# A change to a kernel

A Trainium2 kernel in Tile. Each change is traced through the code before it is run; then its result is given, and at the end why.

## The inputs

From the reference program:

~~~python
D_MODEL = 1024
BATCH = 1
SEQ = 4096
DEPTH = 2
DEC_BATCH = 1
DEC_SEQ = 64
PAST_LEN = 256
CHUNK = 64
N_A = DEPTH // 2
N_B = DEPTH - N_A
D_CONV = D_MODEL
CONV_WIDTH = 31
N_HEADS = 16
N_KV_HEADS = 2
GROUP = N_HEADS // N_KV_HEADS
HEAD_DIM = 64
ATTN_DIM = N_HEADS * HEAD_DIM
KV_DIM = N_KV_HEADS * HEAD_DIM
WINDOW = 128
WINDOW_CHUNKS = WINDOW // CHUNK
EPS = 1e-6
NEG_INF = -1e30
kernel_name = 'streaming_conformer_swa_sink_yoco'
_drawn_inputs = setup_inputs
def setup_inputs(seed: int = 0) -> dict:
    key = jax.random.key(seed)
    ks = jax.random.split(key, 24)
    f32 = jnp.float32
    def nrm(k, shape, scale):
        return jax.random.normal(k, shape, f32) * scale
    rows = min(WINDOW, PAST_LEN)
    return {
        'x_prompt': nrm(ks[0], (BATCH, SEQ, D_MODEL), 1.0),
        'x_sample': nrm(ks[1], (DEC_BATCH, DEC_SEQ, D_MODEL), 1.0),
        'state_conv': nrm(ks[2], (N_A, DEC_BATCH, CONV_WIDTH - 1, D_CONV), 0.5),
        'cache_k': nrm(ks[3], (DEC_BATCH, rows, N_KV_HEADS, HEAD_DIM), 1.0),
        'cache_v': nrm(ks[4], (DEC_BATCH, rows, N_KV_HEADS, HEAD_DIM), 1.0),
        'a_pre_g': 1.0 + nrm(ks[5], (N_A, D_MODEL), 0.05),
        'a_w_in': nrm(ks[6], (N_A, D_MODEL, 3 * D_CONV), D_MODEL ** -0.5),
        'a_b_in': nrm(ks[7], (N_A, 3 * D_CONV), 0.02),
        'a_w_dw': nrm(ks[8], (N_A, CONV_WIDTH, D_CONV), CONV_WIDTH ** -0.5),
        'a_b_dw': nrm(ks[9], (N_A, D_CONV), 0.02),
        'a_ln_g': 1.0 + nrm(ks[10], (N_A, D_CONV), 0.05),
        'a_ln_b': nrm(ks[11], (N_A, D_CONV), 0.02),
        'a_w_out': nrm(ks[12], (N_A, D_CONV, D_MODEL), D_CONV ** -0.5),
        'a_b_out': nrm(ks[13], (N_A, D_MODEL), 0.02),
        'a_post_g': 1.0 + nrm(ks[14], (N_A, D_MODEL), 0.05),
        'kv_g': 1.0 + nrm(ks[15], (D_MODEL,), 0.05),
        'w_kv': nrm(ks[16], (D_MODEL, 2 * KV_DIM), D_MODEL ** -0.5),
        'b_pre_g': 1.0 + nrm(ks[17], (N_B, D_MODEL), 0.05),
        'b_w_in': nrm(ks[18], (N_B, D_MODEL, 2 * ATTN_DIM), D_MODEL ** -0.5),
        'b_sinks': nrm(ks[19], (N_B, N_HEADS), 0.5),
        'b_w_out': nrm(ks[20], (N_B, ATTN_DIM, D_MODEL), ATTN_DIM ** -0.5),
        'b_post_g': 1.0 + nrm(ks[21], (N_B, D_MODEL), 0.05),
    }
def setup_inputs(seed=0):
    import zlib
    import numpy as np
    out = dict(_drawn_inputs(seed))
    spreads = {}
    factors = {'a_ln_b': 2.735, 'b_sinks': 3.232}
    for name, (base, spread) in spreads.items():
        noise = np.random.default_rng([zlib.crc32(name.encode()), seed]).standard_normal(out[name].shape)
        drawn = base * np.exp(spread * noise) if base else spread * noise
        out[name] = __import__('jax').numpy.asarray(drawn.astype(out[name].dtype))
    for name, factor in factors.items():
        out[name] = (out[name] * factor).astype(out[name].dtype)
    return out
~~~

## The kernel

This version passes the check below. Parts that the changes do not touch are left out, as marked.

~~~python
from collections import deque
from contextlib import ExitStack
import numpy as np
import concourse.bass as bass
import concourse.tile as tile
from concourse import mybir
from concourse.masks import make_identity
from concourse._compat import with_exitstack
F16 = mybir.dt.float16
F32 = mybir.dt.float32
AF = mybir.ActivationFunctionType
ALU = mybir.AluOpType
PSUM = bass.MemoryType.PSUM
DRAM = bass.MemoryType.DRAM
P = 128
D = 1024
KB = D // P
G4 = P // 4
GF = D // 4
W31 = 31
HALO = W31 - 1
CH = 64
# ... lines 23 to 26 left out
SX = 16.0
SW = 64.0
SP = SX * SW
SQ = 4.0
SN = 512.0
TA = 512
TB = 256
KH = KB // 2
# ... lines 35 to 47 stand in the diff
    ("load", 6), ("loadg", 2), ("var", 3), ("sum1", 5), ("gate", 1), ("low", 1), ("center", 4), ("yadd", -1),
    ("silu", 2), ("sum2", 4), ("half0", 0), ("bcast", 3), ("yout", -1), ("mean", 5), ("half1", 0),
)
EARLY_D = 5.0
TAIL_D = 0.5
TAIL_P = 5.2
EARLY_P = 10.0
# ... lines 55 to 57 left out
R_DW, R_DWB, R_LG, R_LB, R_BIN, R_HIST = 0, 31, 32, 33, 34, 37
NROW = R_HIST + HALO
@with_exitstack
def tile_streaming_conformer(
    ctx: ExitStack,
# ... lines 63 to 65 left out
):
# ... lines 67 to 70 left out
    y_p, y_s = y_p[0], y_s[0]
    SEQ = x_p.shape[0]
    NS = x_s.shape[0]
    NT = SEQ + NS
    cpool = ctx.enter_context(tc.tile_pool(name="const", bufs=1))
    wpool = ctx.enter_context(tc.tile_pool(name="weights", bufs=1))
    dpool = ctx.enter_context(tc.tile_pool(name="scratch", bufs=1, space=DRAM))
# ... lines 78 to 85 stand in the diff
        out = []
        t = 0
        for n in sizes:
            out.append((t, n, x_p, y_p, t, False))
            t += n
        assert t == SEQ
        return out, (SEQ, NS, x_s, y_s, 0, True)
# ... lines 93 to 98 left out
    c_scr = dpool.tile([KB, P, NT], F32, name="c_scr")
    g_scr = dpool.tile([KB, P, NT], F32, name="g_scr")
    u_scr = dpool.tile([KB, P, HALO + CH], F32, name="u_scr")
    x1_scr = dpool.tile([NT, D], F32, name="x1_scr")
    def slot(shape, dt, name):
        return wpool.tile(shape, dt, tag="w", name=name, bufs=NSLOT)
    class Weight:
        def __init__(self, name):
            self.t = [[slot([P, 2, KH, HN], F16, f"{name}_{k}{n}") for n in range(2)] for k in range(2)]
        def at(self, z, kb, c0, cn):
            return self.t[kb // KH][c0 // HN][:, z, kb % KH, c0 % HN : c0 % HN + cn]
    class Narrow:
        def __init__(self, name):
            self.t = slot([P, 2, KB, 2 * P], F16, name)
        def at(self, z, kb, c0, cn):
            return self.t[:, z, kb, c0 : c0 + cn]
    w_a = Weight("w_a")
    w_gl = Weight("w_gl")
    w_gt = Weight("w_gt")
    def split_weight(dst, src, st, kbs, c0, cn, dc0, gain, pool_hi=False, now=True, quads=False):
# ... lines 119 to 127 left out
        def split():
            for i, kb in enumerate(kbs):
                hi = dst.at(0, kb, dc0, cn)
                lo = dst.at(1, kb, dc0, cn)
                sc = SW if gain is None else gsc[:, gain, kb : kb + 1]
# ... lines 133 to 172 left out
    def transpose_x(xh, n, hi, lo, half, name):
        ps = pst.tile([P, 4, P], F32, tag="tr", name=f"pst_{name}_{half}")
        for k in range(4):
            kb = half * 4 + k
            nc.tensor.transpose(ps[:, k, :n], xh[:n, kb * P : (kb + 1) * P], ident[:n, :n])
        nc.scalar.copy(hi, ps[:, :, :n])
        nc.vector.tensor_tensor(out=lo, in0=ps[:, :, :n], in1=hi, op=ALU.subtract)
    main_w = ExitStack()
    wk = ctx.enter_context(tc.tile_pool(name="wk", bufs=1))
    tn = ctx.enter_context(tc.tile_pool(name="tiny", bufs=1))
    sm = main_w.enter_context(tc.tile_pool(name="sm", bufs=2))
    ones = sm.tile([P, P], F32, tag="ones", name="ones", bufs=1)
    nc.gpsimd.memset(ones, 1.0 / D)
    pt = sm.tile([P, KB, NROW], F32, tag="pt", name="pt", bufs=1)
    wdw = pt[:, :, R_DW : R_DW + W31]
    def big(shape, dt, name):
        return wk.tile(shape, dt, tag="big", name=name, bufs=6)
    def quad(shape, dt, name):
        return wk.tile(shape, dt, tag="quad", name=name, bufs=8)
    ltiles = [(i * P, P, x_p, i * P) for i in range(SEQ // P)]
    ltiles.append((SEQ, NS, x_s, 0))
    def column_sum(src, n, name):
        s4 = sm.tile([P, 4, P], F32, tag="s4", name=f"s4_{name}", bufs=2)
# ... lines 196 to 199 left out
    L = [dict(t=t) for t in ltiles]
    def ln_load(ti):
        t0, n, _, _ = L[ti]["t"]
        L[ti]["c"] = c = quad([P, KB, P], F32, f"c_{ti}")
        nc.sync.dma_start(out=c[:, :, :n], in_=c_scr[:, :, t0 : t0 + n].rearrange("k p t -> p k t"))
    def ln_loadg(ti):
        t0, n, _, _ = L[ti]["t"]
# ... lines 207 to 244 left out
    def ln_silu(ti):
# ... lines 246 to 251 left out
        for kb in range(KB):
            nc.scalar.activation(
                c[:, kb, :n], c[:, kb, :n], AF.Silu,
                scale=pt[:, kb, R_LG : R_LG + 1], bias=pt[:, kb, R_LB : R_LB + 1],
# ... lines 256 to 275 left out
    la_fns = dict(
        load=ln_load, loadg=ln_loadg, center=ln_center, silu=ln_silu, sum2=ln_sum2, var=ln_var, gate=ln_gate,
# ... lines 278 to 281 left out
    def pl_tile(tag, name):
        if rowv["early"] is None:
            return rowv["pool"].tile([P, D], F32, tag=tag, name=name)
# ... lines 285 to 293 left out
    def out_half(h):
        def run(ti):
            t0, n, xsrc, s0 = L[ti]["t"]
            hl = L[ti]["hl"]
            if h == 0:
                L[ti]["x"] = x = pl_tile("x", f"xr_{ti}")
                nc.sync.dma_start(out=x[:n], in_=xsrc[s0 : s0 + n, :])
            wts = [(hl[:, 0, kb, :n], hl[:, 1, kb, :n]) for kb in range(KB)]
            def mov(g):
                return [(w_oa.at(0, kb, g * HN, HN), w_oa.at(1, kb, g * HN, HN)) for kb in range(KB)]
            if n < P:
                if h == 0:
                    p0, p1 = ps_mm([P, 512], f"psy_{ti}_0"), ps_cv([P, 512], f"psy_{ti}_1")
                    mm3_pair(p0[:n], p1[n : 2 * n], wts, mov(0), mov(1))
# ... lines 308 to 314 stand in the diff
    def y_add(ti):
        n = L[ti]["t"][1]
        dst = L[ti]["dst"]
        ssq = tn.tile([P, 2], F32, tag="ssqy", name=f"sy_{ti}", bufs=4)
        for h in range(2):
            hs = slice(h * 512, h * 512 + 512)
            nc.vector.tensor_tensor(out=dst[h], in0=L[ti]["ps"][h], in1=rowv["bo"][:n, hs], op=ALU.add)
            nc.scalar.activation(
                L[ti]["hl"][:n, 0, 4 * h : 4 * h + 4], dst[h].rearrange("p (k t) -> p k t", k=4),
                AF.Square, scale=1.0 / SP, accum_out=ssq[:n, h : h + 1],
            )
        nc.gpsimd.tensor_tensor(out=ssq[:n, 0:1], in0=ssq[:n, 0:1], in1=ssq[:n, 1:2], op=ALU.add)
        L[ti]["r"] = rstd_of(tn, ssq[:n, 0:1], n, 1.0 / D, EPS, f"ry_{ti}")
        for h in range(2):
            hs = slice(h * 512, h * 512 + 512)
            nc.vector.tensor_tensor(out=dst[h], in0=dst[h], in1=rowv["pga"][:n, hs], op=ALU.mult)
    def y_out(ti):
        t0, n, _, _ = L[ti]["t"]
        x = L[ti]["x"]
        for h in range(2):
            hs = slice(h * 512, h * 512 + 512)
            nc.vector.scalar_tensor_tensor(
                out=x[:n, hs], in0=L[ti]["dst"][h], scalar=L[ti]["r"][:n, 0:1], in1=x[:n, hs],
                op0=ALU.mult, op1=ALU.add,
            )
        nc.sync.dma_start(out=x1_scr[t0 : t0 + n, :], in_=x[:n])
    def y_add_sb(ti):
        n = L[ti]["t"][1]
        L[ti]["y"] = y = pl_tile("y", f"y_{ti}")
        for h in range(2):
            hs = slice(h * 512, h * 512 + 512)
            nc.vector.tensor_tensor(out=y[:n, hs], in0=L[ti]["ps"][h], in1=rowv["bo"][:n, hs], op=ALU.add)
        junk = L[ti]["hl"][:n, 0]
        ssq = tn.tile([P, 1], F32, tag="ssqy", name=f"sy_{ti}", bufs=4)
        nc.scalar.activation(
            junk, y[:n].rearrange("p (k t) -> p k t", k=KB), AF.Square, scale=1.0 / SP, accum_out=ssq[:n]
        )
        L[ti]["r"] = rstd_of(tn, ssq[:n], n, 1.0 / D, EPS, f"ry_{ti}")
    def y_out_sb(ti):
        t0, n, _, _ = L[ti]["t"]
        y, x = L[ti]["y"], L[ti]["x"]
        nc.vector.scalar_tensor_tensor(
            out=y[:n], in0=y[:n], scalar=L[ti]["r"][:n, 0:1], in1=rowv["pga"][:n], op0=ALU.mult, op1=ALU.mult
        )
        nc.gpsimd.tensor_tensor(out=x[:n], in0=x[:n], in1=y[:n], op=ALU.add)
        nc.sync.dma_start(out=x1_scr[t0 : t0 + n, :], in_=x[:n])
    la_fns.update(
        half0=out_half(0), half1=out_half(1),
        yadd=lambda ti: (y_add_sb if ti < Y_SB else y_add)(ti),
        yout=lambda ti: (y_out_sb if ti < Y_SB else y_out)(ti),
# ... lines 365 to 370 stand in the diff
        sizes = [TA] * (SEQ // TA)
        bl, sb = blocks(sizes)
        bl.append(sb)
# ... lines 374 to 417 stand in the diff
        nc.sync.dma_start(out=apg, in_=ins["a_pre_g"])
        loads[0]()
        ps = pst.tile([P, 4, P], F32, tag="tr", name="pst_apg")
        for kb in range(KB):
            nc.tensor.transpose(ps[:, 0, kb : kb + 1], apg[:, kb * P : (kb + 1) * P], ident[:1, :1])
        nc.vector.tensor_scalar_mul(gsc[:, 0, :], ps[:, 0, :KB], SW)
        nc.vector.memset(halo_p, 0.0)
        def load_params():
            rows = quad([NROW, D], F32, "rows")
            def row(r, n, src):
                nc.sync.dma_start(out=rows[r : r + n, :], in_=src)
            row(R_BIN, 3, ins["a_b_in"][0].rearrange("(r n) -> r n", r=3))
            row(R_DW, W31, ins["a_w_dw"][0])
            row(R_DWB, 1, ins["a_b_dw"])
            row(R_LG, 1, ins["a_ln_g"])
            row(R_LB, 1, ins["a_ln_b"])
            row(R_HIST, HALO, ins["state_conv"][0, 0])
            for half in range(2):
                ps = pst.tile([P, 4, P], F32, tag="tr", name=f"pst_rows_{half}")
                for k in range(4):
                    kb = half * 4 + k
                    nc.tensor.transpose(
                        ps[:, k, :NROW], rows[:NROW, kb * P : (kb + 1) * P], ident[:NROW, :NROW]
                    )
                nc.vector.tensor_copy(pt[:, half * 4 : half * 4 + 4, :], ps[:, :, :NROW])
            nc.vector.tensor_scalar_mul(ba, pt[:, :, R_BIN], SP)
            nc.vector.tensor_scalar_mul(wdw, wdw, 1.0 / SP)
            nc.vector.tensor_scalar_mul(halo_s, halo_s, SP)
        def load_gains():
            rows = big([G4, 4 * G4], F32, "gains")
# ... lines 448 to 450 left out
            gt = rows[:, 2 * G4 : 4 * G4]
            nc.vector.transpose(gt, gr)
            gt = gt.rearrange("c (i g b) -> c i g b", i=2, g=4)
            for g in range(4):
                nc.vector.tensor_scalar_mul(gsc[g * G4 : g * G4 + G4, 1:3, :], gt[:, :, g, :], SW)
        a_w = ins["a_w_in"][0]
# ... lines 457 to 463 stand in the diff
            return split_weight(dst, a_w, st, list(range(KB)), base + c0, cn, c0, 0, True, False)
        def proj(hT, w, col, T, name):
            ps = ps_mm([P, TA], name)
            o = ps[:, :T]
            wts = [(w.at(0, kb, col, P), w.at(1, kb, col, P)) for kb in range(KB)]
            step = P * 2 if name in SPLIT_FIRST else T
            for c0 in range(0, T, step):
                cs = slice(c0, c0 + step)
                mov = [(hT[kb // 4][:, kb % 4, cs], hT[2 + kb // 4][:, kb % 4, cs]) for kb in range(KB)]
                mm3(ps[:, cs], wts, mov)
            return o
        def state_out(dst, halos):
            st = big([HALO, D], F32, "st_out")
            for half in range(2):
                ps = pst.tile([P, 4, P], F32, tag="tr", name=f"pst_st_{half}")
                for k in range(4):
                    nc.tensor.transpose(ps[:HALO, k, :], halos[:, half * 4 + k, :], ident)
                nc.scalar.activation(
                    st[:, half * 512 : half * 512 + 512],
                    ps[:HALO].rearrange("p a b -> p (a b)"),
                    AF.Copy,
                    scale=1.0 / SP,
                )
# ... lines 487 to 507 stand in the diff
                        AF.Identity,
                        scale=wdw[:, j, k : k + 1],
                        bias=pt[:, j, R_DWB : R_DWB + 1] if k == 0 else 0.0,
                    )
                    pacc = box["pacc"]
                    if k > 0:
                        nc.gpsimd.tensor_tensor(out=pacc[:, :T], in0=pacc[:, :T], in1=dst[:, :T], op=ALU.add)
                    if k == POOL_TAPS - 1:
                        box["ready"] = clock["slot"] + LAG
                return run
            def tap(k):
# ... lines 519 to 526 stand in the diff
                        out=dst[:, :T],
                        in0=u[:, k : k + T],
                        scalar=wdw[:, j, k : k + 1],
                        in1=src[:, :T],
                        op0=ALU.mult,
                        op1=ALU.add,
                    )
                    if k == W31 - 1:
                        clock["u"] -= 1
                        nc.sync.dma_start(out=c_scr[j, :, t0 : t0 + T], in_=dst[:, :T])
                return run
            for k in range(POOL_TAPS):
# ... lines 539 to 564 stand in the diff
            credit[key] += amount
            while q and credit[key] > 0:
                cost, run, box = q[0]
                if box is not None and box.get("ready", 1 << 30) > clock["slot"]:
                    break
                q.popleft()
                run()
                credit[key] -= cost
            credit[key] = min(credit[key], 3.0)
        def force():
            cost, run, box = dq[0]
            if box.get("ready") is None:
                pq.popleft()[1]()
            else:
                dq.popleft()
                run()
        def gate_slot(b, hT, j):
            t0, T = bl[b][:2]
            ps = proj(hT, w_gt, j * P, T, f"ps_gt_{b}_{j}")
            sg = pa.tile([P, TA], F32, tag="sig", name=f"sg_{b}_{j}")
            nc.scalar.activation(
# ... lines 586 to 623 stand in the diff
        def glu_slot(b, hT, j):
# ... lines 625 to 649 stand in the diff
            sig = sigs[b] = pa.tile([P, TA], F32, tag="sig", name=f"sig_{b}_{j}")
# ... lines 651 to 708 stand in the diff
        w_oa = Weight("w_oa")
        oaj = deque((c0, k0) for c0 in (0, 512) for k0 in range(0, KB, 2))
        def w_oa_job():
            c0, k0 = oaj.popleft()
            st = big([P, 2, 512], F32, "wst")
            split_weight(w_oa, ins["a_w_out"][0], st, [k0, k0 + 1], c0, 512, c0, None)
        ec = [slot([P, 2, D], F32, f"early_{z}") for z in range(4)]
        load_rows(ec[0][:, 0, :], ec[0][:, 1, :])
        rowv["early"] = ec
        for q_, args in enumerate(tail):
# ... lines 719 to 723 left out
            gate_slot(*args)
            clock["slot"] += 1
            pump(pq, "p", TAIL_P)
            pump(dq, "d", TAIL_D)
        while oaj:
            w_oa_job()
        for ti in range(EARLY):
            la_iter(ti, la_fns)
            clock["slot"] += 2
            pump(pq, "p", EARLY_P)
            pump(dq, "d", EARLY_D)
# ... lines 735 to 740 stand in the diff
    h_scr = dpool.tile([nb, 4, P, KB * TB], F16, name="h_scr")
    q_scr = dpool.tile([nb, 2, 2, P, 2, 4, P], F16, name="q_scr")
    k_scr = dpool.tile([2, P, SEQ], F16, name="k_scr")
    v_scr = dpool.tile([SEQ, 2, P], F16, name="v_scr")
    wg_scr = dpool.tile([2, P, 2, KH, HN], F16, name="wg_scr")
    wob_scr = dpool.tile([4, P, 2, KH, HN], F16, name="wob_scr")
    k_scs = dpool.tile([2, P, WIN + CH], F16, name="k_scs")
    v_scs = dpool.tile([WIN + CH, 2, P], F16, name="v_scs")
# ... lines 749 to 752 left out
    nc.gpsimd.tensor_scalar(fv[:, 0], fv[:, 0], scalar1=1.0 / D, scalar2=None, op0=ALU.mult)
# ... lines 754 to 756 left out
    for j in range(4):
        nc.gpsimd.tensor_scalar(gq[:, j], gsc[:, 2], scalar1=2.0**j, scalar2=None, op0=ALU.mult)
    OPS = ("A11", "S1", "S2", "A12", "S3", "A22", "S4")
    def queued():
        es = ExitStack()
        for e in (nc.scalar, nc.vector, nc.gpsimd):
            seen = (x for x in reversed(nc.cur_bb.bb.instructions) if x.engine == e.engine)
            es.enter_context(tc.issue_after(next(seen)))
        return es
    def strassen_chunk(pool, dst, names, base, i, hc):
        HC = HN // 2
        box = {}
        def load():
            box["st"] = st = pool.tile([P, 2, 2, HC], F32, tag="st", name="wst", bufs=1)
# ... lines 771 to 777 left out
        def comp():
            st = box["st"]
# ... lines 780 to 823 left out
    def strassen(w, h, t, tmp, out, nm):
        def bl(kh, th):
# ... lines 826 to 829 left out
        def cp(name, src):
            X[name] = tmp(f"{name}_{nm}", name)
            nc.scalar.copy(X[name], src)
        def p1():
            X["X"] = ps_mm([P, KH, P], f"sx_{nm}")
            sprod(X["X"], w["A11"], bl(0, 0), True, False)
            cp("P1", X["X"])
        def p5():
            X["Z"] = ps_cz([P, KH, P], f"sz_{nm}")
# ... lines 839 to 842 left out
        def p2():
            X["W"] = ps_mm([P, KH, P], f"sw_{nm}")
            sprod(X["W"], w["A12"], bl(1, 0), True, True)
# ... lines 846 to 848 left out
            cp("U3", X["X"])
            out(1, 1, X["Z"], X["U3"])
        def p4():
            sprod(X["X"], w["A22"], tl(3), False, True)
            out(1, 0, X["X"], None)
        def p3():
# ... lines 855 to 863 stand in the diff
        for i in range((T + P - 1) // P):
            n = min(P, T - i * P)
            x = big([P, 4, GF], F32, f"x1_{b}_{i}")
            src = x1_scr[t0 + i * P : t0 + i * P + n, :].rearrange("(j r) (g f) -> g r j f", r=G4, g=4)
            for g in range(4):
                nc.sync.dma_start(out=x[g * G4 : g * G4 + G4, : n // G4], in_=src[g])
            xs.append({"x": x})
        return xs
    def prep_x1(b, xs):
        t0, T, _, _, _, samp = bb[b]
        hT = [quad([P, KB, TB], F16, f"hTb_{b}_{z}") for z in range(2)]
        tT = [quad([P, 4, KH, P], F16, f"tTb_{b}_{z}") for z in range(1 if samp else 2)]
        steps = []
        for i in range((T + P - 1) // P):
            n = min(P, T - i * P)
            box = xs[i]
            def norm(i=i, n=n, box=box):
                x, nj = box["x"], n // G4
                ssq = tn.tile([P, 4], F32, tag="ssqx4", name=f"ssqx_{b}_{i}")
                for j in range(nj):
                    nc.scalar.activation(
                        hT[1][:, 2 * j : 2 * j + 2, i * P : i * P + P], x[:, j].rearrange("p (k t) -> p k t", k=2),
                        AF.Square, scale=1.0 / SX, accum_out=ssq[:, j : j + 1],
                    )
                tot = pst.tile([P, 4, P], F32, tag="tr", name=f"tot_{b}_{i}")
                nc.tensor.matmul(tot[:, 0, :nj], fold, ssq[:, :nj], start=True, stop=True)
                r = box["r"] = tn.tile([P, 4], F32, tag="rr4", name=f"rx_{b}_{i}")
                nc.vector.tensor_scalar(
                    r[:, :nj], tot[:, 0, :nj], scalar1=EPS / (SX * SX), scalar2=None, op0=ALU.add
                )
                nc.gpsimd.tensor_tensor(
                    out=r[:, :nj], in0=r[:, :nj], in1=neghalf.to_broadcast([P, nj]), op=ALU.pow
                )
            def tr(half, i=i, n=n, box=box):
                if 2 * half * G4 >= n:
                    return
                x = box["x"]
                ps = pst.tile([P, 2, GF], F32, tag="tr", name=f"pst_b{b}_{i}_{half}")
                xt = x[:, 2 * half : 2 * half + 2].rearrange("p j (k t) -> p (j k t)", t=G4)
                xt = xt.rearrange("p (k t) -> p k t", k=KB)
                for j in range(2):
                    nc.scalar.activation(
                        ps[:, j], x[:, 2 * half + j], AF.Copy, scale=box["r"][:, 2 * half + j : 2 * half + j + 1]
                    )
                for j in range(2):
                    nc.vector.transpose(xt[:, :, j * G4 : j * G4 + G4], ps[:, j].rearrange("p (k t) -> p k t", t=G4))
                tk = slice(i * P + half * CH, i * P + half * CH + CH)
                nc.scalar.copy(hT[0][:, :, tk], xt)
                nc.vector.tensor_tensor(out=hT[1][:, :, tk], in0=xt, in1=hT[0][:, :, tk], op=ALU.subtract)
# ... lines 913 to 921 left out
        def sums(part):
            def run():
                if samp:
                    if part == 0:
                        x = xs[0]["x"].rearrange("p j f -> p (j f)")[:, : KB * CH].rearrange("p (k t) -> p k t", k=KB)
                        d = big([P, KH, CH], F32, "dx_s")
                        nc.gpsimd.tensor_tensor(out=d, in0=x[:, KH:], in1=x[:, :KH], op=ALU.subtract)
                        nc.scalar.copy(tT[0][:, 0, :, :CH], d)
                        nc.vector.tensor_tensor(out=tT[0][:, 1, :, :CH], in0=d, in1=tT[0][:, 0, :, :CH], op=ALU.subtract)
                    return
                sub = ALU.subtract
                if part == 0:
                    tf = xs[0]["tf"] = big([P, 2, 2, KH, CH], F32, f"tf_{b}_0")
                    nc.gpsimd.tensor_tensor(out=tf[:, 0], in0=xv(1, 1), in1=xv(1, 0), op=sub)
                    nc.gpsimd.tensor_tensor(out=tf[:, 1], in0=tf[:, 0], in1=xv(0, 0), op=ALU.add)
                    split_t(2, tf[:, 0])
                    split_t(1, tf[:, 1])
                else:
                    t2 = xs[0]["tf"]
                    tf = big([P, 2, 2, KH, CH], F32, f"tf_{b}_1")
                    nc.gpsimd.tensor_tensor(out=tf[:, 0], in0=xv(1, 0), in1=xv(0, 0), op=sub)
                    nc.gpsimd.tensor_tensor(out=tf[:, 1], in0=xv(0, 1), in1=t2[:, 1], op=sub)
                    split_t(0, tf[:, 0])
                    split_t(3, tf[:, 1])
# ... lines 946 to 964 left out
    def samp_half(w, h, t, half, ps):
        for j in range(KH):
            cs = slice(j * P, j * P + P)
# ... lines 968 to 978 left out
    def proj_qkv(b, ht, pool):
        t0, T, _, _, _, samp = bb[b]
        hT, tT = ht
# ... lines 982 to 996 left out
        def k_job():
            if samp:
                ck = big([P, D], F32, "cache_k")
                nc.sync.dma_start(out=ck[:, :P], in_=ins["cache_k"][0].rearrange("t k d -> t (k d)"))
                psk = pst.tile([P, 4, P], F32, tag="tr", name="ps_ck")
                nc.tensor.transpose(psk[:, 0, :], ck[:, :P], ident)
                put_k(psk[:, 0, :], P, 1.0, k_scs[:, :, 0:WIN], "ko_c")
                cv = big([P, D], F32, "cache_v")
# ... lines 1005 to 1010 left out
        def v_job(i):
            n = min(P, T - i * P)
            last = samp or t0 + i * P + n == SEQ
# ... lines 1014 to 1027 left out
        def put_q(kv, th, src):
# ... lines 1029 to 1032 left out
            scale = SQ * 2.0 ** (4 * kv) / 8.0 / SP
# ... lines 1034 to 1059 left out
    with ExitStack() as ph:
        pl = ph.enter_context(tc.tile_pool(name="pl", bufs=2, reuse_waits="tile"))
# ... lines 1062 to 1067 left out
        wjobs = deque()
        def kv_chunk(k0):
            box = {}
            def load():
                st = pl.tile([P, 4, 2 * P], F32, tag="st", name="wst", bufs=1)
# ... lines 1073 to 1076 left out
        wjobs.extend(kv_chunk(k0) for k0 in (0, 4))
        wjobs.extend(strassen_chunk(pl, wq, OPS, 0, i, hc) for i in range(KH) for hc in range(2))
        wnext = []
        early = deque()
        for ti in range(EARLY, len(L) + 1):
# ... lines 1082 to 1094 left out
            elif wjobs:
                load, comp = wjobs.popleft()
# ... lines 1097 to 1100 left out
    stp = ctx.enter_context(tc.tile_pool(name="stp", bufs=1))
    CT = {}
    HT = {}
    def gate_load(b):
        t0, T, _, _, _, samp = bb[b]
# ... lines 1106 to 1122 left out
    def gate_jobs(b):
        t0, T, _, _, _, samp = bb[b]
        gts = CT.setdefault(b, {})["gts"] = {}
# ... lines 1126 to 1162 left out
    def load_v(key, src, n):
        v = vt[key] = stp.tile([P, 3, 2, P], F16, tag="v", name=f"v_{key}", bufs=4)
        nc.sync.dma_start(out=v[:n, 0], in_=src)
        for half in range(2):
            hs = slice(half * 64, half * 64 + 64)
# ... lines 1168 to 1170 left out
    def load_att(b):
        t0, T, _, _, _, samp = bb[b]
        if b == 0:
            qs = [big([P, 4, TB // CH, P], F16, f"qs_{b}_{kv}") for kv in range(2)]
        else:
            both = slot([P, 2, 4, TB // CH, P], F16, f"qs_{b}")
# ... lines 1177 to 1194 left out
        ks = stp.tile([P, 2, 2, P + TB], F16, tag="ks", name=f"ks_{b}", bufs=2)
        src = k_scs if samp else k_scr
        c0, a0 = (0, 0) if samp else (max(0, t0 - P), P if b == 0 else 0)
        c1 = WIN + CH if samp else t0 + T
        for half in range(2):
# ... lines 1200 to 1211 left out
    with ExitStack() as ph:
        p3 = ph.enter_context(tc.tile_pool(name="p3", bufs=2, reuse_waits="tile"))
# ... lines 1214 to 1217 left out
        def put_w_ob(g, k):
            box = {}
            def load():
                box["st"] = st = p3.tile([P, HN], F32, tag="wos", name=f"wob_{g}_{k}", bufs=1)
# ... lines 1222 to 1233 left out
        nxt = deque(early)
# ... lines 1235 to 1265 left out
        for z, nm in enumerate(OPS[5:]):
            nc.sync.dma_start(out=wg[nm], in_=wg_scr[z])
    w_ob = Weight("w_ob")
    with ExitStack() as ph:
        pb = ph.enter_context(tc.tile_pool(name="pb", bufs=2, reuse_waits="tile"))
# ... lines 1271 to 1312 left out
                st = u["st"] = pb.tile([P, 5, 2, 4], F32, tag="st", name=f"st_{nm}")
# ... lines 1314 to 1356 left out
                ps = pst.tile([P, 4, P], F32, tag="tr", name=f"ptr_{nm}_{kind}")
# ... lines 1358 to 1417 left out
                    box["ssq"] = tn.tile([P, 2], F32, tag="ssqy", name=f"ssqy_{b}_{i}", bufs=4)
# ... lines 1419 to 1450 left out
        for c0 in (0, 512):
# ... lines 1452 to 1463 left out
        def force(key):
            while any(k == key for _, k, _ in fill):
                _, _, fn = fill.popleft()
                fn()
        units = [(b, i, kv) for b in range(nb) for i in range((bb[b][1] + P - 1) // P) for kv in range(2)]
        sc, stats = att_scores(*units[0])
        for fn in sc:
            fn()
        stats()
        for _, fn in gate_jobs(0):
# ... lines 1474 to 1547 left out
~~~

## The check

Each version is built for the chip and then run in the instruction-level simulator with its race detector on. The run must end, and the outputs must be finite and agree with the reference within bounds. A version can fail by a data race, a semaphore race, a deadlock, NaN or inf, wrong values, a read of memory that it has not written, or a refusal by the build. The simulator fills memory that was never written with NaN and refuses most reads of bytes that still belong to an earlier tile. Tile gives a tile its slot at its first write; tiles of one tag take their slots in the order in which the code first writes them, while other ready work may be reordered; a deadlock over slots is found when the kernel is built. The race detector takes semaphore waits and drains, with what follows from them, as order. Queue order serves between TensorE's matmuls and transposes, except in the row-tile case below; on another engine it does not order a compute instruction's write after an earlier compute instruction's read, whatever the distance. It also counts as data races, when nothing orders them, two engines on one PSUM bank and 32-partition quadrant, reads included; two matmuls from different row tiles of one tiling mode into one bank and quadrant; and two Pool instructions in which different Q7 cores both read or both write the same 16 partitions, the cores being counted from each operand's start partition. A wait on an engine's compute instruction covers its earlier compute instructions. Most reads of SBUF or PSUM bytes last written under another tensor's name are refused, padding included.

## Change 1, to the kernel above

~~~diff
--- before.py
+++ after.py
@@ -35,13 +35,13 @@
 HN = 512
 NSLOT = 13
 POOL_TAPS = 12
-GATE_TAIL = 1
-SPLIT_FIRST = ("ps_gl_0_0", "ps_a_0_0", "ps_gl_0_1", "ps_a_0_1")
+SPLIT_FIRST = ("ps_gl_0_0", "ps_a_0_0", "ps_gl_1_0", "ps_a_1_0")
 END_F = 0.7
-SAMP_AT = 1
+SAMP_AT = 2
+TC = 2 * TA
 EARLY = 10
 Y_SB = 10
-LA_LAST = {12: -6, 15: -5, 19: -4}
+LA_LAST = {36: -6, 39: -5, 43: -4}
 LA_TAIL = ((), (-3,), (), (-2,), (), (-1,), (), ())
 OA_TAIL = (1, 1, 1, 1, 1, 1, 1, 1)
 LA_ORDER = (
@@ -78,8 +78,9 @@
     pst = ctx.enter_context(tc.tile_pool(name="ps", bufs=2, space=PSUM))
     def ps_mm(shape, name):
         return pst.tile(shape, F32, tag="mm", name=name, bufs=3)
+    pcv = {}
     def ps_cv(shape, name):
-        return pst.tile(shape, F32, tag="cv", name=name, bufs=2)
+        return pcv["pool"].tile(shape, F32, tag="cv", name=name)
     def ps_s2(shape, name):
         return pst.tile(shape, F32, tag="s2", name=name, bufs=1)
     def blocks(sizes):
@@ -308,7 +309,7 @@
                     L[ti]["ps"] = p0[:n], p1[n : 2 * n]
                     L[ti]["dst"] = p0[:n], p1[:n]
                 return
-            ps = (ps_cv if h else ps_mm)([P, 512], f"psy_{ti}_{h}")
+            ps = (ps_cv if h and pcv else ps_mm)([P, 512], f"psy_{ti}_{h}")
             mm3(ps, wts, mov(h), True)
             L[ti]["ps"] = L[ti]["dst"] = L[ti].get("ps", ()) + (ps,)
         return run
@@ -365,6 +366,7 @@
     )
     with ExitStack() as ph:
         pa = ph.enter_context(tc.tile_pool(name="pa", bufs=2, reuse_waits="tile"))
+        pac = ph.enter_context(tc.tile_pool(name="pac", bufs=1, space=PSUM))
         ba = pa.tile([P, KB], F32, tag="ba", name="ba", bufs=1)
         halo_p = pa.tile([P, KB, HALO], F32, tag="halo_p", name="halo_p", bufs=1)
         halo_s = pt[:, :, R_HIST : R_HIST + HALO]
@@ -374,44 +376,39 @@
         SB = len(bl) - 1
         def in_jobs(b):
             t0, T, xsrc, _, s0, samp = bl[b]
-            if b == 0:
-                hT = []
-            elif samp:
-                hs = big([P, 4 * 4, NS], F16, "hT_s")
-                hT = [hs[:, 4 * q : 4 * q + 4, :] for q in range(4)]
-            else:
-                hT = [quad([P, 4, TA], F16, f"hT_{b}_{q}") for q in range(4)]
-            loads, norms, trs = [], [], []
+            hT = []
+            def alloc():
+                if samp:
+                    hs = sm.tile([P, 4 * 4, NS], F16, tag="s4", name="hT_s", bufs=2)
+                    hT.extend(hs[:, 4 * q : 4 * q + 4, :] for q in range(4))
+                else:
+                    hT.extend((big if b % 3 == 1 else quad)([P, 4, TA], F16, f"hT_{b}_{q}") for q in range(4))
             def mk(i):
                 n = min(P, T - i * P)
                 box = {}
                 tk = slice(i * P, i * P + n)
-                new = big
                 def load():
-                    box["x"] = new([P, D], F32, f"x_{b}_{i}")
+                    box["x"] = big([P, D], F32, f"x_{b}_{i}")
                     nc.sync.dma_start(out=box["x"][:n], in_=xsrc[s0 + i * P : s0 + i * P + n, :])
                 def norm():
-                    box["xh"] = new([P, D], F32, f"xh_{b}_{i}")
                     ssq = tn.tile([P, 1], F32, tag="ssqx", name=f"ssq_{b}_{i}", bufs=4)
-                    nc.scalar.activation(
-                        box["xh"][:n], box["x"][:n], AF.Square, scale=1.0 / SX, accum_out=ssq[:n]
-                    )
+                    junk = pa.tile([P, D], F16, tag="sig", name=f"junk_{b}_{i}")
+                    nc.scalar.activation(junk[:n], box["x"][:n], AF.Square, scale=1.0 / SX, accum_out=ssq[:n])
                     box["r"] = rstd_of(tn, ssq[:n], n, 1.0 / D, EPS / (SX * SX), f"r_{b}_{i}")
                 def scale():
+                    x = box["x"][:n]
                     if b == 0:
-                        nc.vector.tensor_scalar_mul(box["xh"][:n], box["x"][:n], box["r"][:n, 0:1])
+                        nc.vector.tensor_scalar_mul(x, x, box["r"][:n, 0:1])
                     else:
-                        nc.scalar.activation(box["xh"][:n], box["x"][:n], AF.Copy, scale=box["r"][:n, 0:1])
+                        nc.scalar.activation(x, x, AF.Copy, scale=box["r"][:n, 0:1])
                 def tr(half):
-                    return lambda: transpose_x(
-                        box["xh"], n, hT[half][:, :, tk], hT[2 + half][:, :, tk], half, f"a{b}_{i}"
-                    )
-                return load, norm, scale, tr(0), tr(1)
-            for i in range((T + P - 1) // P):
-                l, nm, sc, ta, tb = mk(i)
-                loads.append(l)
-                norms.append(nm)
-                trs.append((sc, ta, tb))
+                    def run():
+                        if not hT:
+                            alloc()
+                        transpose_x(box["x"], n, hT[half][:, :, tk], hT[2 + half][:, :, tk], half, f"a{b}_{i}")
+                    return run
+                return load, norm, (scale, tr(0), tr(1))
+            loads, norms, trs = zip(*(mk(i) for i in range((T + P - 1) // P)))
             return hT, loads, norms, trs
         hT, loads, norms, trs = in_jobs(0)
         apg = big([1, D], F32, "apg")
@@ -457,7 +454,7 @@
         def load_wa(dst, base, c0, cn):
             step = 1024 // cn
             for k0 in range(0, KB, step):
-                st = big([P, step, cn], F32, "wst")
+                st = quad([P, step, cn], F32, "wst")
                 split_weight(dst, a_w, st, list(range(k0, k0 + step)), base + c0, cn, c0, 0, True)
         def fetch_wa(dst, base, c0, cn):
             st = quad([P, KB, cn], F32, "wst")
@@ -487,21 +484,27 @@
             nc.sync.dma_start(out=dst, in_=st)
         dq, pq = deque(), deque()
         credit = {"d": 0.0, "p": 0.0}
-        clock = {"slot": 0, "pacc": 0, "u": 0}
+        clock = {"slot": 0, "pacc": 0, "u": 0, "prod": 0}
+        prods = slot([P, 2, TC], F32, "prods")
         LAG = 2
         def conv_jobs(b, j, u, T):
-            t0 = bl[b][0]
+            t0 = bl[2 * b][0]
             cd = (T + 124) / 960.0
             cp = (2.5 * T + 190) / 1200.0
             box = {}
             def prod(k):
                 def run():
                     if k == 0:
-                        while clock["pacc"] >= 3:
+                        while clock["pacc"] >= 2:
                             force()
                         clock["pacc"] += 1
-                        box["pacc"] = pa.tile([P, TA], F32, tag="pacc", name=f"pacc_{b}_{j}", bufs=3)
-                    dst = box["pacc"] if k == 0 else pa.tile([P, TA], F32, tag="prod", name=f"pr_{b}_{j}_{k}", bufs=5)
+                        box["pacc"] = pa.tile([P, TC], F32, tag="pacc", name=f"pacc_{b}_{j}")
+                    if k == 0:
+                        dst = box["pacc"]
+                    else:
+                        clock["prod"] += 1
+                        z = clock["prod"] % 3
+                        dst = prods[:, z] if z < 2 else pa.tile([P, TC], F32, tag="prod", name=f"pr_{b}_{j}_{k}", bufs=1)
                     nc.scalar.activation(
                         dst[:, :T],
                         u[:, k : k + T],
@@ -519,8 +522,8 @@
                 def run():
                     if k == POOL_TAPS:
                         clock["pacc"] -= 1
-                        box["acc"] = ps_cv([P, TA], f"acc_{b}_{j}")
-                        box["cout"] = pa.tile([P, TA], F32, tag="cout", name=f"c_{b}_{j}")
+                        box["acc"] = pac.tile([P, TC], F32, tag="acc", name=f"acc_{b}_{j}")
+                        box["cout"] = pa.tile([P, TC], F32, tag="cout", name=f"c_{b}_{j}", bufs=1)
                     src = box["pacc"] if k == POOL_TAPS else box["acc"]
                     dst = box["cout"] if k == W31 - 1 else box["acc"]
                     nc.vector.scalar_tensor_tensor(
@@ -539,26 +542,27 @@
                 pq.append((cp if k else 0.0, prod(k), None))
             for k in range(POOL_TAPS, W31):
                 dq.append((cd, tap(k), box))
-        def conv_s_steps():
+        def conv_s_steps(half):
             box = {}
+            ks = slice(4 * half, 4 * half + 4)
             def load():
-                us = box["us"] = big([P, KB, HALO + CH], F32, "us")
-                nc.sync.dma_start(out=us, in_=u_scr.rearrange("k p t -> p k t"))
-                box["acc"] = ps_s2([P, KB, CH], "acc_s")
+                us = box["us"] = sm.tile([P, 4, HALO + CH], F32, tag="s4", name=f"us_{half}", bufs=2)
+                nc.sync.dma_start(out=us, in_=u_scr[ks].rearrange("k p t -> p k t"))
+                box["acc"] = ps_s2([P, 4, CH], f"acc_s{half}")
             def tap(k):
                 def run():
-                    pr = pa.tile([P, KB, CH], F32, tag="prod", name=f"prs_{k}", bufs=5)
+                    pr = sm.tile([P, 4, CH], F32, tag="s4", name=f"prs_{half}_{k}", bufs=2)
                     nc.gpsimd.tensor_tensor(
                         out=pr, in0=box["us"][:, :, k : k + CH],
-                        in1=wdw[:, :, k : k + 1].to_broadcast([P, KB, CH]), op=ALU.mult,
+                        in1=wdw[:, ks, k : k + 1].to_broadcast([P, 4, CH]), op=ALU.mult,
                     )
                     acc = box["acc"]
                     last = k == W31 - 1
-                    dst = pa.tile([P, KB, CH], F32, tag="cout", name="cs") if last else acc
-                    src = acc if k else pt[:, :, R_DWB : R_DWB + 1].to_broadcast([P, KB, CH])
+                    dst = pr if last else acc
+                    src = acc if k else pt[:, ks, R_DWB : R_DWB + 1].to_broadcast([P, 4, CH])
                     nc.vector.tensor_tensor(out=dst, in0=src, in1=pr, op=ALU.add)
                     if last:
-                        nc.sync.dma_start(out=c_scr[:, :, SEQ : SEQ + CH].rearrange("k p t -> p k t"), in_=dst)
+                        nc.sync.dma_start(out=c_scr[ks, :, SEQ : SEQ + CH].rearrange("k p t -> p k t"), in_=dst)
                 return run
             return [load] + [tap(k) for k in range(W31)]
         def pump(q, key, amount):
@@ -586,38 +590,42 @@
                 sg[:, :T], ps, AF.Silu, scale=1.0 / SP, bias=pt[:, j, R_BIN + 2 : R_BIN + 3]
             )
             nc.sync.dma_start(out=g_scr[j, :, t0 : t0 + T], in_=sg[:, :T])
-        def prep(i):
-            norms[i]()
-            for fn in trs[i]:
+        hT1, loads1, norms1, trs1 = in_jobs(1)
+        def prep(norm, steps):
+            norm()
+            for fn in steps:
                 fn()
         loads[1]()
         gl0 = fetch_wa(w_gl, D, 0, 128)
         loads[2]()
         a0 = fetch_wa(w_a, 0, 0, 128)
-        hT.extend(quad([P, 4, TA], F16, f"hT_0_{q}") for q in range(4))
-        prep(0)
+        prep(norms[0], trs[0])
         gl0()
-        prep(1)
+        prep(norms[1], trs[1])
         loads[3]()
+        prep(norms[2], trs[2])
+        a0()
+        prep(norms[3], trs[3])
+        load_params()
+        for i in range(4):
+            loads1[i]()
+            prep(norms1[i], trs1[i])
         gl1 = fetch_wa(w_gl, D, 128, 128)
-        prep(2)
-        a0()
-        prep(3)
-        load_params()
         a1 = fetch_wa(w_a, 0, 128, 128)
-        gl1()
-        a1()
-        wjobs = {}
+        wjobs = {3: [gl1], 4: [a1]}
         for g in range(4):
-            wjobs.setdefault(6 * g + 2, []).append((w_gt, 2 * D, 256 * g))
+            wjobs.setdefault(6 * g + 1, []).append(lambda g=g: load_wa(w_gt, 2 * D, 256 * g, 256))
             if g < 3:
-                wjobs.setdefault(6 * g + 3, []).append((w_gl, D, 256 * (g + 1)))
-                wjobs.setdefault(6 * g + 4, []).append((w_a, 0, 256 * (g + 1)))
-        ORDER = []
-        for g in range(4):
-            for j in (2 * g, 2 * g + 1):
-                ORDER += [("gl", j), ("a", j)]
-            ORDER += [("gt", 2 * g), ("gt", 2 * g + 1)]
+                wjobs.setdefault(12 * g + 7, []).append(lambda g=g: load_wa(w_gl, D, 256 * (g + 1), 256))
+                wjobs.setdefault(12 * g + 8, []).append(lambda g=g: load_wa(w_a, 0, 256 * (g + 1), 256))
+        def order(p):
+            out = []
+            for j in range(KB):
+                A, B = [("gl", 0, j), ("a", 0, j)], [("gl", 1, j), ("a", 1, j)]
+                h = j // 4
+                gts = [("gt", h, 2 * (j % 4) + z) for z in range(2)]
+                out += A + gts + B if p and not h else A + B + gts
+            return out
         SLOT = 24 * 0.2158
         tail = []
         sjobs = deque()
@@ -625,25 +633,33 @@
             t0, T, _, _, _, samp = bl[b]
             halo = halo_s if samp else halo_p
             ps = proj(hT, w_a, j * P, T, f"ps_a_{b}_{j}")
-            while clock["u"] >= 6:
-                force()
-            if not samp:
+            o = HALO
+            if samp:
+                u = tn.tile([P, HALO + CH], F32, tag="us", name=f"us_{j}")
+            elif b % 2 == 0:
+                while clock["u"] >= 4:
+                    force()
                 clock["u"] += 1
-            u = pa.tile([P, HALO + TA], F32, tag="u", name=f"u_{b}_{j}", bufs=6)
-            nc.scalar.copy(u[:, :HALO], halo[:, j, :])
+                u = ubox[j] = pa.tile([P, HALO + TC], F32, tag="u", name=f"u_{b}_{j}", bufs=4)
+            else:
+                u = ubox[j]
+                o += TA
+            if o == HALO:
+                nc.scalar.copy(u[:, :HALO], halo[:, j, :])
             nc.vector.scalar_tensor_tensor(
-                out=u[:, HALO : HALO + T],
+                out=u[:, o : o + T],
                 in0=ps,
                 scalar=ba[:, j : j + 1],
                 in1=sigs[b][:, :T],
                 op0=ALU.add,
                 op1=ALU.mult,
             )
-            nc.scalar.copy(halo[:, j, :], u[:, T : T + HALO])
             if samp:
-                nc.sync.dma_start(out=u_scr[j], in_=u[:, : HALO + CH])
-            else:
-                conv_jobs(b, j, u, T)
+                nc.scalar.copy(halo[:, j, :], u[:, CH:])
+                nc.sync.dma_start(out=u_scr[j], in_=u)
+            elif b % 2:
+                nc.scalar.copy(halo[:, j, :], u[:, TC:])
+                conv_jobs(b // 2, j, u, TC)
         def sig_slot(b, hT, j):
             T = bl[b][1]
             ps = proj(hT, w_gl, j * P, T, f"ps_gl_{b}_{j}")
@@ -651,58 +667,70 @@
             nc.scalar.activation(
                 sig[:, :T], ps, AF.Sigmoid, scale=1.0 / SP, bias=pt[:, j, R_BIN + 1 : R_BIN + 2]
             )
-        sigs = {}
-        for b in range(SB):
-            t0, T = bl[b][:2]
-            nxt = in_jobs(b + 1) if b + 1 < SB else None
+        sigs, ubox = {}, {}
+        NP = SB // 2
+        sets = {0: hT, 1: hT1}
+        late_prep = []
+        for p in range(NP):
             sched = {}
-            if nxt is not None:
-                for i in range(len(nxt[1])):
-                    sched.setdefault(3 + i, []).append(nxt[1][i])
-                    sched.setdefault(7 + 2 * i, []).append(nxt[2][i])
-                    for z, fn in zip((8, 9, 9), nxt[3][i]):
-                        sched.setdefault(z + 2 * i, []).append(fn)
-            if b + 1 == SAMP_AT:
+            if late_prep:
+                for z, fn in zip((0, 0, 0, 1, 1, 1), late_prep):
+                    sched.setdefault(z, []).append(fn)
+                late_prep = []
+            if p + 1 < NP:
+                a_, b_ = in_jobs(2 * p + 2), in_jobs(2 * p + 3)
+                sets[2 * p + 2], sets[2 * p + 3] = a_[0], b_[0]
+                for i in range(4):
+                    for z, fn in zip((10, 13, 15, 16, 16), (a_[1][i], a_[2][i]) + a_[3][i]):
+                        sched.setdefault(z + 6 * i, []).append(fn)
+                for z, i in ((39, 0), (41, 1)):
+                    sched.setdefault(z, []).append(b_[1][i])
+                for i in range(2):
+                    for fn in (b_[2][i],) + b_[3][i]:
+                        sched.setdefault(44 + i, []).append(fn)
+                    sched.setdefault(45 + i, []).append(b_[1][2 + i])
+                for fn in (b_[2][2],) + b_[3][2]:
+                    sched.setdefault(47, []).append(fn)
+                late_prep = [b_[2][3], *b_[3][3]]
+            if p == 0:
                 hTs, l, nm, tr = in_jobs(SB)
-                for z, fn in zip((17, 18, 19, 20, 20), (l[0], nm[0]) + tr[0]):
+                for z, fn in zip((36, 37, 38, 38, 38), (l[0], nm[0]) + tr[0]):
                     sched.setdefault(z, []).append(fn)
-            both = b == SAMP_AT
-            if b == 2:
+            if p == 1:
                 load_gains()
-            amount = SLOT * T / TA
-            for m, (kind, j) in enumerate(ORDER):
-                if b == 0:
-                    for dst, base, c0 in wjobs.get(m, []):
-                        load_wa(dst, base, c0, 256)
-                late = kind == "gt" and b >= SB - GATE_TAIL
+            for m, (kind, half, j) in enumerate(order(p)):
+                b = 2 * p + half
+                both = b == SAMP_AT
+                if p == 0:
+                    for fn in wjobs.get(m, []):
+                        fn()
+                late = kind == "gt" and b == SB - 1
                 if late:
-                    tail.append((b, hT, j))
+                    tail.append((b, sets[b], j))
                 elif kind == "gl":
-                    sig_slot(b, hT, j)
+                    sig_slot(b, sets[b], j)
                 elif kind == "a":
-                    glu_slot(b, hT, j)
+                    glu_slot(b, sets[b], j)
                     if both:
                         sig_slot(SB, hTs, j)
                         glu_slot(SB, hTs, j)
                 else:
-                    gate_slot(b, hT, j)
+                    gate_slot(b, sets[b], j)
                     if both:
                         gate_slot(SB, hTs, j)
                 for fn in sched.get(m, []):
                     fn()
-                if nxt is None and m in LA_LAST:
+                if p + 1 == NP and m in LA_LAST:
                     la_iter(LA_LAST[m], la_fns)
                 if not late:
                     clock["slot"] += 1
-                    pump(pq, "p", amount)
-                    pump(dq, "d", amount - (0.8 if kind == "a" else 0.2))
+                    pump(pq, "p", SLOT)
+                    pump(dq, "d", SLOT - (0.8 if kind == "a" else 0.2))
                 if sjobs and not late:
                     sjobs.popleft()()
-            if both:
+            if p == SAMP_AT // 2:
                 state_out(cv_s[0, 0], halo_s)
-                sjobs.extend(conv_s_steps())
-            if nxt is not None:
-                hT = nxt[0]
+                sjobs.extend(conv_s_steps(0) + conv_s_steps(1))
         state_out(cv_p[0, 0], halo_p)
         while sjobs:
             sjobs.popleft()()
@@ -735,6 +763,7 @@
         pump(pq, "p", 1e9)
         clock["slot"] += LAG
         pump(dq, "d", 1e9)
+    pcv["pool"] = ctx.enter_context(tc.tile_pool(name="pcv", bufs=2, space=PSUM))
     bb, sb = blocks([TB] * (SEQ // TB))
     bb.append(sb)
     nb = len(bb)
@@ -855,9 +884,7 @@
             sprod(X["Z"], w["S4"], bl(1, 1), False, True)
             out(0, 1, X["Z"], X["U2"])
         return [p1, p5, p6, p2, p7, p4, p3]
-    cz = {"tag": "cv", "bufs": 2}
-    def ps_cz(shape, name):
-        return pst.tile(shape, F32, tag=cz["tag"], name=name, bufs=cz["bufs"])
+    ps_cz = ps_cv
     def load_x1(b):
         t0, T, _, _, _, _ = bb[b]
         xs = []
~~~

### Trace

1. The hunks, in the diff's order.
 - Constants: `SAMP_AT = 2`, new `TC = 2 * TA` = 1024, and new `LA_LAST` keys.
 - `ps_cv` now draws on a pool opened later, held in `pcv`.
 - `out_half` uses `ps_mm` for h=1 while `pcv` is empty.
 - New PSUM pool `pac`, bufs=1.
 - `in_jobs`: `hT` is allocated lazily. The sample block uses `sm` tag "s4", blocks with `b % 3 == 1` use `big`, and the others use `quad`. Scaling is done in place, and the junk goes to tag "sig".
 - `load_wa` stages in `quad`, not `big`.
 - Conv: pair-wide `u`, `pacc`, `prod`, `cout` and `acc`, plus `prods` in a weight slot.
 - `conv_s_steps` works in halves on "s4" and "s2".
 - Main loop: pairs of blocks, with new `wjobs`, `order` and `sched` tables.
 - `pcv` opens after the phase, and `ps_cz` becomes `ps_cv`.

2. PSUM banks. `pst` holds tr 2, mm 3 and s2 1, which is 6 banks. `acc` is `[P, TC]` F32 = 4096 B = 2 banks, bufs=1, giving 8. After `ph` closes, `pac` is gone and `pcv` takes 2 banks, giving 8 again. Only VectorE touches `acc`. `dq` is in order, so job j's tap 30 is emitted before job j+1's first write. This closes.

3. Does any `ps_cv` call run with `pcv` empty? In the EARLY loop `out_half(1)` tests `if h and pcv`. The `n < P` branch belongs to the sample tile, index 32, beyond EARLY = 10. That branch runs after `pcv["pool"]` is set, so this closes. With both halves in mm, `yadd` at -1 stands before `half0` in `LA_ORDER`, so two of the three mm slots are held between iterations. The printed lines give no excess.

4. Weight slots. `prods` is `[P, 2, TC]` F32 = 8192 B, and a weight slot `[P, 2, KH, HN]` F16 = 2·4·512·2 = 8192 B. w_a, w_gl and w_gt take 4 each and `prods` 1, so 13 = NSLOT. Later w_gt 4, `prods` 1, w_oa 4 and `ec` 4 make 13. This closes.

5. Space in `pa`, with padding to 32 B.
 - Before: u 6·2176 = 13056, sig 4096, pacc 6144, prod 10240, cout 4096, which is 37632.
 - After: u 4·4224 = 16896, sig 4096, pacc 8192, prod 4096, cout 4096, which is 37376.
 - `tn` gains "us" of 384 B, so the net growth is 128 B. The whole total cannot be formed, and the growth is small.

6. The "s4" tag, 2 slots of 2048 B. `hT_s` is 16·64·2 = 2048 B, with its last reads in p=1. `us_0` takes 94·4·4 = 1504 B, and the `prs` tiles of 1024 B follow in the other slot while `us_0` stays live. Slots come from a free pool, so `prs_0_1` takes the slot freed by `prs_0_0`. The 64 `sjobs` use the 48 slots of p=2 and m=0..15 of p=3, before `LA_LAST` starts at 36. This closes.

7. Are the weights ready in p=0? `order(0)` gives for each j: gl0, a0, gl1, a1, gt, gt at m = 6j..6j+5.
 - `gl1` at m=3 and `a1` at m=4 serve j=1 at m=6 and 7.
 - w_gt group g loads at 6g+1 and is used at 6g+4.
 - w_gl group g+1 loads at 12g+7 and is used at 12g+12. w_a loads at 12g+8 and is used at 12g+13.

 The order of writes before reads is right, provided each staging tile gets a slot.

8. The `big` tag, 6 slots. During the prologue x_0_* and apg are freed. Then x_1_0 and four hT_1 tiles (1 % 3 == 1) make 5, and x_1_1 makes 6. x_1_2 reuses x_1_0's slot. In the loop, hT_1's 4 plus one or two x tiles make at most 6. This closes.

9. The `quad` tag, 8 slots, in p=0. hT_0 takes 4 at the first `tr` of block 0. The wst tiles for gl0 and a0 and the parameter rows come and go. After the prologue the holders are hT_0 (4), wst gl1 and wst a1, so 6.
 - m=1: `load_wa(w_gt, ..., 0)` stages two tiles in the 2 free slots.
 - m=3 and m=4: gl1 and a1 are split and freed. Holders: hT_0, 4.
 - m=7, 8, 13: staging tiles with 4 slots free. This is fine.

10. m=16. `sched` for `a_ = in_jobs(2)` is `zip((10, 13, 15, 16, 16), ...)` over load, norm, scale, tr(0), tr(1) for i=0. At m=16 `tr(0)` finds `hT` empty and calls `alloc()`. With b=2, `b % 3` is 2, so the four tiles are `quad`. `tr(0)` first writes hT[0] and hT[2], and `tr(1)` first writes hT[1] and hT[3]. The holders are now hT_0 (4) and hT_2 (4), which fills all 8 slots.

11. m=19. `wjobs[19]` holds `load_wa(w_gt, 2 * D, 768, 256)` from 6·3+1 and `load_wa(w_gl, D, 512, 256)` from 12·1+7. Each does `st = quad([P, step, cn], F32, "wst")`, with step 1024/256 = 4. This is a ninth tile of the tag. Can any holder be released first?
 - hT_0 is read by gt half 0 at m=22 and 23 (j=6, 7), by gl/a j=4 at m=24 and 25, and up to m=42 and 43. The proj at m=22 reads w_gt columns 768 and up, which are written from this very staging tile. The proj at m=24 reads w_gl columns 512 and up, from the second.
 - hT_2 is read by projections only in p=1, and `tr` for i=1..3 still writes it at m=22, 28 and 34.

 No holder can be freed before the staging tile is filled, split and used.

12. Could reordering rescue it by first-writing wst before hT_2? Tiles of one tag are first written in code order, and hT_2's four first writes at m=16 precede wst's at m=19. `wst` also cannot take a `big` slot, because tags do not share slots. So wst waits for an hT_0 slot, hT_0 waits for its projections at m=22 and later, and those wait for the split of wst. The cycle does not depend on timing. Later jobs at m=20, 31 and 32 meet the same full tag.

13. Remaining places.
 - `u` is guarded by `clock["u"] >= 4` with bufs=4, and `conv_jobs` for the pair is queued after the odd block's write.
 - `pacc` is guarded at 2.
 - The rotating `prods` halves are ordinary tracked WAR.
 - "sig" with junk at m=44 holds sig_1_7 and junk, which fits in 2.
 - hT_3 first-writes at m=44, after hT_0's last read at m=43, which fits.
 - The left-out lines of `split_weight` do not alter that the DMA fills `st` from this tag.

14. Weighing. The slot cycle at m=19 of the first pair is certain on every schedule and is found when the kernel is built. The possible space overrun from 128 B more is weak. The forecast is a deadlock over the "quad" slots, caused by `load_wa` moving to `quad` while hT_0 and hT_2 occupy all eight.

Verdict before the run: it deadlocks (chance of passing: 4 in 100).

### Result

The version deadlocked.

~~~text
DeadlockException: Deadlock detected!
Tile us_1_3049 (needed by I-3050, InstTensorCopy from kernel.py::648) is waiting for a slot of tag 'us' of pool 'tiny' (bufs=1); all of that tag's slots are held by us_0_2726.
Tile wst_1285 (needed by I-1286, InstDMACopy from kernel.py::128) is waiting for a slot of tag 'quad' of pool 'wk' (bufs=8); all of that tag's slots are held by hT_0_0_142, hT_0_1_143, hT_0_2_144, hT_0_3_145, hT_2_0_1185, hT_2_1_1186, hT_2_2_1187, hT_2_3_1188.
Tile x_8_0_2091 (needed by I-2092, InstDMACopy from kernel.py::392) is waiting for a slot of tag 'big' of pool 'wk' (bufs=6); all of that tag's slots are held by hT_1_0_288, hT_1_1_289, hT_1_2_290, hT_1_3_291, x_2_2_1500, x_2_3_1738.
Tile u_2_0_2671 (needed by I-2672, InstTensorCopy from kernel.py::648) is waiting for a slot of tag 'u' of pool 'pa' (bufs=4); all of that tag's slots are held by u_0_4_1608, u_0_5_1865, u_0_6_2123, u_0_7_2364.
If the tiles on a line above must be live at the same time, raise bufs= for their tag or give some of them another tag.
  line 1571, in kernel: with _tile.TileContext(nc, schedule_with_timeline_sim=True) as tc:
~~~

## Trying a fix

Steps 10 to 12 found this fault: line two's wst_1285 lacks a ninth "quad" slot beside hT_0_0 to hT_0_3 and hT_2_0 to hT_2_3. The "us", "big" and "u" lines follow from it. `load_wa` must stage elsewhere; "big" has a recyclable slot.

~~~diff
--- before.py
+++ after.py
@@ -455,5 +455,5 @@
             step = 1024 // cn
             for k0 in range(0, KB, step):
-                st = quad([P, step, cn], F32, "wst")
+                st = big([P, step, cn], F32, "wst")
                 split_weight(dst, a_w, st, list(range(k0, k0 + step)), base + c0, cn, c0, 0, True)
         def fetch_wa(dst, base, c0, cn):
~~~

At m=19, 20, 31 and 32 "big" holds four hT_1 tiles and one x_2 tile, so successive wst tiles recycle the sixth slot, and their splits need no projection. At m=1, 7, 8 and 13 at least one slot is also free. All staging ends before x_3_0 and x_3_1 fill the tag. Quad then peaks at eight without staging. The risks left are the 128 B of growth and pressure on "big" in the tail, where hT_7 holds four slots. Chance of passing: 77 in 100.

The patched version passed the check.

The run confirms that the cycle is gone and that no second fault lay behind it, within the simulator; the patched version was not run on a chip. The patch cures the fault; the order it brings is that of the first writes and slot waits in "big". That the splits need no projection rests in part on left-out lines of `split_weight`, and the pass bears it out. It gives up one line of the change, the staging of `load_wa` in "quad", and keeps the pairing of blocks. In return, staging shares six slots with `hT_1` and the x tiles.

## Why change 1 failed

Tiles of one tag share its `bufs` slots and take them in code order. The check states the order, and the message states the counts. A staging tile must therefore find a slot whose holder can be released without the weights being staged. Before the change, the two sets of activation tiles that could be live together also filled "quad", but `load_wa` staged through `big`, so the weights never waited for those sets.

On a chip. The build stops while the instructions are being ordered, so no program exists and nothing reaches a chip.

The trace in hindsight. The forecast was right and the cause is the reported one. Step 11, on the holders counted in step 10, decided it.

One detail of step 11 is false: the gt projection at m=22 reads columns "written from this very staging tile", with w_gl's coming "from the second". The g=1 pass of the `wjobs` loop appends the w_gl job to key 19 before the g=3 pass appends the w_gt job. The first staging tile at m=19 therefore serves w_gl columns 512 and up, needed at m=24. The cycle holds either way.

The pass of the patched version closes the doubts on PSUM, space, weight slots and the "s4" and "u" tags as far as the check goes.

To carry over. When staging tiles move to a tag that longer-lived tiles share, count that tag's holders at each staging call, and check whether any holder can be released before the staged weights are used.
